# A change to a kernel

A Trainium2 kernel in raw Bass. Each change is traced through the code before it is run; then its result is given, and at the end why.

## The inputs

From the reference program:

~~~python
D_MODEL = 1024
BATCH = 1
SEQ = 1024
DEPTH = 2
GRID_W = 64
CTX_LEN = 256
EPS = 1e-6
ATTN_QBLOCK = 128
ROPE_BASE = 10000.0
MLA_HEADS = 8
MLA_Q_RANK = 384
MLA_KV_RANK = 256
MLA_NOPE = 64
MLA_ROPE = 32
MLA_V = 64
ROPE_PAIRS = MLA_ROPE // 4
MLSTM_HEADS = 4
MLSTM_DH = 128
MLSTM_CONV = 3
MLSTM_CHUNK = 64
GLA_HEADS = 4
GLA_DK = 64
GLA_DV = 128
GLA_GATE_RANK = 16
GLA_TAU = 16.0
GLA_CHUNK = 64
NA_HEADS = 8
NA_DH = 64
NA_KH = 8
NA_KW = 16
BRANCH_A = MLA_HEADS * MLA_V
BRANCH_B = MLSTM_HEADS * MLSTM_DH
BRANCH_C = GLA_HEADS * GLA_DV
BRANCH_D = NA_HEADS * NA_DH
EVEN_SPLITS = (MLA_Q_RANK, MLA_KV_RANK, MLA_ROPE, BRANCH_B, BRANCH_B, BRANCH_B, BRANCH_B, 4 * MLSTM_HEADS, BRANCH_A + BRANCH_B)
ODD_SPLITS = (GLA_HEADS * GLA_DK, GLA_HEADS * GLA_DK, BRANCH_C, 2 * GLA_GATE_RANK, BRANCH_D, BRANCH_D, BRANCH_D, BRANCH_C + BRANCH_D)
EVEN_IN = sum(EVEN_SPLITS)
ODD_IN = sum(ODD_SPLITS)
DEPTH_2 = 1
N_MEM = 256
MEM_HEADS = 4
MEM_HEAD_DIM = 128
LRU_BLOCK = 64
def setup_inputs(seed=0):
    out = dict(first_inputs(seed))
    for name, value in second_inputs(seed + 1).items():
        if name != "x":
            out[name + "_2"] = value
    return out
def setup_inputs(seed=0):
    import zlib
    import numpy as np
    out = dict(_drawn_inputs(seed))
    spreads = {}
    factors = {'l0_norm': 5.104,
     'l0_b_mod': 2.871,
     'l0_mla_q_norm': 8.0,
     'l0_mla_w_uq': 4.925,
     'l0_mla_kv_norm': 8.0,
     'l0_mlstm_conv_b': 8.0,
     'l0_mlstm_b_i': 8.0,
     'l0_mlstm_norm': 6.343,
     'l1_norm': 3.585,
     'l1_b_mod': 3.457,
     'l1_gla_norm': 7.071,
     'l1_na_rpb': 8.0,
     'g_mix_2': 2.896,
     'b_gate_2': 23.756,
     'conv_b_2': 2.951,
     'b_rg_a_2': 57.2,
     'b_rg_x_2': 54.913,
     'rel_bias_2': 8.0,
     'g_mem_2': 8.0,
     'g_mlp_2': 4.398}
    for name, (base, spread) in spreads.items():
        noise = np.random.default_rng([zlib.crc32(name.encode()), seed]).standard_normal(out[name].shape)
        drawn = base * np.exp(spread * noise) if base else spread * noise
        out[name] = __import__('jax').numpy.asarray(drawn.astype(out[name].dtype))
    for name, factor in factors.items():
        out[name] = (out[name] * factor).astype(out[name].dtype)
    return out
~~~

## The kernel

This version passes the check below. Parts that the changes do not touch are left out, as marked.

~~~python
import math
from contextlib import ExitStack
import numpy as np
import concourse.bass as bass
from concourse import mybir
F32 = mybir.dt.float32
ALU = mybir.AluOpType
ACT = mybir.ActivationFunctionType
AX = mybir.AxisListType.X
P = 128
D = 1024
KD = D // P
NCTX, NLAT = 256, 1024
T = NCTX + NLAT
# ... lines 15 to 17 left out
WORDS = 51200
KV_WEIGHTS = 7680 + 5120 + 2560 + 1280 + 6400 + 3072
class Memory:
    whole, top = None, 0
# ... lines 22 to 24 left out
    Memory.spent, Memory.spent_by = Memory.sems, Memory.held
    Memory.sems, Memory.held = [], ExitStack()
# ... lines 27 to 31 left out
    Memory.spent, Memory.spent_by = [], None
class Stage:
# ... lines 34 to 40 left out
        Memory.top = self.bottom
        return self.stack.__exit__(*e)
    def sb(self, name, shape, dt=F32):
        words = 1
        for n in shape[1:]:
            words *= n
        a = Memory.whole[0:shape[0], Memory.top:Memory.top + words]
        Memory.top += -(-words // 8) * 8
        assert Memory.top <= WORDS, (self.name, name, Memory.top)
        dims = " ".join(f"d{n}" for n in range(len(shape) - 1))
        return a.rearrange(f"p ({dims}) -> p {dims}", **{f"d{n}": w for n, w in enumerate(shape[1:])})
    def ps(self, name, shape, dt=F32):
        return self.stack.enter_context(self.nc.psum_tensor(f"{self.name}_{name}", shape, dt))
    def sem(self, name):
        self.sems.append(Memory.held.enter_context(self.nc.semaphore(f"{self.name}_{name}")))
        Memory.sems.append(self.sems[-1])
        return self.sems[-1]
    def queue_sem(self, name):
        return Memory.kept.enter_context(self.nc.semaphore(f"{self.name}_{name}"))
    def go_to(self, at):
        assert Memory.top <= at, (Memory.top, at)
        Memory.top = at
# ... lines 63 to 66 left out
def column_sums(nc, bank, acc, ones, tiles):
    for t in tiles:
        last = nc.tensor.matmul(bank[:, t:t + 1], acc[:, t * P:(t + 1) * P], ones[:, 0:1], start=True, stop=True)
    return last
def spread(nc, bank, rcol, ident, tiles):
    for a, t in enumerate(tiles):
        last = nc.tensor.matmul(bank[:, a * P:(a + 1) * P], rcol[:, t:t + 1].broadcast_to([P, P]), ident[:], start=True, stop=True)
    return last
# ... lines 75 to 78 left out
def modulation(nc, name, io, mod, gain, H, rcol, ones, ident, eps):
    NC = NB = 4
    with Stage(nc, name) as s:
# ... lines 82 to 84 left out
        sq, total = s.sb("sq", [P, 2, T]), s.sb("total", [P, T])
# ... lines 86 to 88 left out
        acc = s.ps("acc", [P, 2, 512])
# ... lines 90 to 93 left out
        hsq, added, ssum, rooted = (s.sem(c) for c in ("hsq", "added", "ssum", "rooted"))
        in_sem, zeroed, silued = s.sem("in"), s.sem("zeroed"), s.sem("silued")
        w_ready = [s.sem(f"w_ready{i}") for i in range(NC)]
        mm_done, copied, turned = s.sem("mm_done"), s.sem("copied"), s.sem("turned")
# ... lines 98 to 149 left out
        def _(dve):
            nc.vector.memset(sc[:], 0.0).then_inc(zeroed, 1)
            def add(k):
                dve.wait_ge(hsq, k + 1)
                dve.drain()
                nc.vector.tensor_tensor(total[:], total[:], sq[:, k % 2, :], ALU.add).then_inc(added, 1)
            def copy(c):
                dve.wait_ge(mm_done, c + 1)
                if c >= 2:
                    dve.wait_ge(turned, c - 1)
                nc.vector.tensor_copy(part[:, c % 2, :], acc[:, c % 2, :]).then_inc(copied, 1)
# ... lines 161 to 170 left out
            nc.vector.reciprocal(rcol[:, 0:TT], rcol[:, 0:TT])
# ... lines 172 to 174 left out
            for v in range(2):
                nc.vector.tensor_tensor(mod[:, 0:2 * KD, v], col[:, :, v], b[:, 0:2 * KD], ALU.add)
# ... lines 177 to 183 stand in the diff
        steps += [("up", f + 1, j) for j in range(KD)]
        steps += [("down", f, j) for j in range(KD)]
    NS = len(steps)
    last_up = max(n for n, st in enumerate(steps) if st[0] == "up")
    ups = [sum(1 for st in steps[:n] if st[0] == "up") for n in range(NS + 1)]
    downs = [n - ups[n] for n in range(NS + 1)]
    ends = [(half, j) for half in range(2) for j in range(KD)]
# ... lines 191 to 221 stand in the diff
            for j in range(NS - last_up - NB, KD):
                sp.dma_start(x[:, j, :], io["w_mlp_out"][(3 * KD + j) * P:(3 * KD + j + 1) * P, :]).then_inc(end_ready[j], 16)
            for n, (half, k) in enumerate(ends):
                sp.wait_ge(fin, n + 1)
                sp.dma_start(io["out"][k * P:(k + 1) * P, half * 512:half * 512 + 512],
                             acc[:, k, half * 512:half * 512 + 512]).then_inc(out, 16)
# ... lines 228 to 255 stand in the diff
                    pe.wait_ge(end_ready[j], 16)
                if n < 6:
                    pe.wait_ge(added, downs[NS] - 3 + n // 2)
                else:
                    pe.wait_ge(end_add, n - 5)
                for k in range(KD):
                    if n == 0:
                        pe.wait_ge(squared, 3 * KD + k + 1)
                    last = nc.tensor.matmul(bank(n % 6), x[:, j, k * P:(k + 1) * P], hid[:, 1, k, half * 512:half * 512 + 512],
                                            start=k == 0, stop=k == KD - 1)
                last.then_inc(end_mm, 1)
            def sums_of(half):
                pe.wait_ge(sq_add, (KD - 1) * (half + 1))
                if half == 0:
                    pe.wait_ge(added, downs[NS])
# ... lines 271 to 273 left out
                last.then_inc(ssum, 1)
            def spread_out(half):
                pe.wait_ge(rinvd, half + 1)
                spread(nc, bank(6 + half), rcol, ident, range(4 * half, 4 * half + 4)).then_inc(spreaded, 1)
# ... lines 278 to 283 left out
                end_step(n)
            sums_of(1)
# ... lines 286 to 291 stand in the diff
                    if ups[n] >= 2:
                        act.wait_ge(squared, ups[n] - 1)
                    nc.scalar.activation(ev[:, ups[n] % 2, :], prod[:, n % NB, :], ACT.Relu).then_inc(relued, 1)
            def root(half):
                act.wait_ge(ssum, half + 1)
                nc.scalar.activation(rcol[:, 4 * half:4 * half + 4], bank(7)[:, 0:4], ACT.Sqrt, bias=eps, scale=1.0 / D).then_inc(rooted, 1)
            for n, (half, j) in enumerate(ends):
                act.wait_ge(end_add, n + 1)
                if n == 0:
                    nc.scalar.activation(ev[:, 0, 0:1], eps, ACT.Sqrt)
# ... lines 302 to 304 left out
                nc.scalar.activation(sq[:, j % 2, :] if j else total[:, o:o + 512], acc[:, j, o:o + 512], ACT.Square).then_inc(sqd, 1)
                if n == 9:
                    root(0)
# ... lines 308 to 319 stand in the diff
                    nc.vector.tensor_tensor(hid[:, f % 2, j, :], ev[:, ups[n] % 2, :], ev[:, ups[n] % 2, :],
                                            ALU.mult).then_inc(squared, 1)
                else:
                    dve.wait_ge(mm_done, n + 1)
                    nc.vector.tensor_tensor(acc[:, j, :], prod[:, n % NB, :], acc[:, j, :], ALU.add).then_inc(added, 1)
            def add_square(n):
                half, j = ends[n]
                o = half * 512
                if j:
                    dve.wait_ge(sqd, n + 1)
                    dve.drain()
                    nc.vector.tensor_tensor(total[:, o:o + 512], total[:, o:o + 512], sq[:, j % 2, :], ALU.add).then_inc(sq_add, 1)
            def inverse(half):
                dve.wait_ge(rooted, half + 1)
# ... lines 334 to 340 stand in the diff
            for n, (half, j) in enumerate(ends):
                dve.wait_ge(end_mm, n + 1)
                to = acc[:, j, half * 512:half * 512 + 512]
                nc.vector.tensor_tensor(to, bank(n % 6), to, ALU.add).then_inc(end_add, 1)
                if n:
                    add_square(n - 1)
# ... lines 347 to 350 left out
            add_square(15)
# ... lines 352 to 356 left out
def gemm_tm(nc, name, x, kt, t0, tn, w_dram, n, out_dram):
    with Stage(nc, name) as s:
        w = s.sb("w", [P, kt, n])
        ev = s.sb("ev", [P, 2, n])
        cols = chunks(0, n)
        prod = s.ps("prod", [P, 2, len(cols) * 512])
# ... lines 363 to 391 left out
    def __init__(self, q, keys, vt, out, bias=None):
        self.q, self.keys, self.vt, self.out, self.bias = q, keys, vt, out, bias
# ... lines 394 to 414 left out
def mla_block(nc, name, U, H, io, v_dram, a_dram, n_dram, f_dram, o_dram, mod, gain, rcol, mod1, ones, ident, eps, ahead):
    TILES, CH, evc = mla_stream()
    NT, NCH, NW, NE = len(TILES), len(CH), 7, 2
# ... lines 418 to 440 left out
    scale = 96 ** -0.5
    with Stage(nc, name) as s:
# ... lines 443 to 447 left out
        RING, K, V = 0, 7680, 7680 + 5120
        QS = V + 2560
        LAT = QS + 1280
# ... lines 451 to 456 left out
        lat = part(LAT, 5, T)
        uqw, ukw, uvw = part(WM, 8, 384), part(WM + 3072, 4, 256), part(WM + 4096, 4, 256)
        tab = part(WM + 5120, T)
        sq, rinv = part(K, 2, T), part(K + 2560, T)
        t1, ev = part(V, T), part(V + T, NE, 512)
# ... lines 462 to 467 left out
        banks = s.ps("banks", [P, 8, 512])
# ... lines 469 to 471 left out
        w_ready = [s.sem(f"w_ready{i}") for i in range(NW)]
# ... lines 473 to 475 left out
        misc_in, g_in, g_out, wm_in = (s.queue_sem(c) for c in ("misc_in", "g_in", "g_out", "wm_in"))
        biased, logged, g_max, floored = (s.sem(c) for c in ("biased", "logged", "g_max", "floored"))
        squared, summed, rooted, scaled, roped, kr_mm = (s.sem(c) for c in ("squared", "summed", "rooted", "scaled", "roped", "kr_mm"))
        spreaded, lifted, normed = s.sem("spreaded"), s.sem("lifted"), s.sem("normed")
# ... lines 480 to 486 left out
            def load_w(t):
                if t >= NW:
                    sp.wait_ge(chunked, end_of[t - NW])
                what, j = TILES[t]
                if what == "mod":
                    src = io["l1_w_mod"][j * P:(j + 1) * P, :] if j < 24 else io["l0_w_gate"][(j - 24) * P:(j - 23) * P, :]
                else:
                    src = io["l0_w_in"][l0_row(what, j):l0_row(what, j) + P, :]
                sp.dma_start(w[:, t % NW, :], src).then_inc(w_ready[t % NW], 16)
# ... lines 496 to 974 left out
def mlstm_block(nc, name, U, H, io, v_dram, a_dram, n_dram, f_dram, o_dram, mod, mod1, gain, rcol, ones, ident, eps, ahead, ahead_at):
    DH = 128
    scale = DH ** -0.5
    TILES, CH, fill = mlstm_stream()
    NT, NCH, NW, NO = len(TILES), len(CH), 4, 8
# ... lines 980 to 987 left out
    with Stage(nc, name) as s:
# ... lines 989 to 1001 left out
        EA, EX = s.sb("EA", [P, 3, 2, TT]), s.sb("EX", [P, 2, 3, 2, TT])
# ... lines 1003 to 1008 left out
        total, osq = flat[:, 0:T], flat[:, T:T + 1024].rearrange("p (a t) -> p a t", a=2)
# ... lines 1010 to 1012 left out
        banks = s.ps("banks", [P, 8, 512])
        w_ready = [s.sem(f"w_ready{i}") for i in range(NW)]
# ... lines 1015 to 1020 left out
        sgd, hmd, sqd, ssd, rooted, normed = (s.sem(c) for c in ("sgd", "hmd", "sqd", "ssd", "rooted", "normed"))
        h_in, osqd, added, ssum, rootc = (s.sem(c) for c in ("h_in", "osqd", "added", "ssum", "rootc"))
# ... lines 1023 to 1027 left out
            def load_w(t):
                if t >= NW:
                    if t - NW < NT:
                        sp.wait_ge(chunked, end_of[t - NW])
                    else:
                        sp.wait_ge(omm, 3 * (t - NW - NT + 1))
                if t < NT:
                    r = l0_row(*TILES[t])
                    src = io["l0_w_in"][r:r + P, :]
                else:
                    src = io["l0_w_out"][(t - NT) * P:(t - NT + 1) * P, :]
                sp.dma_start(w[:, t % NW, :], src).then_inc(w_ready[t % NW], 16)
# ... lines 1040 to 1453 left out
            def add_square(n):
                o, wd = T3[n % 3]
                dve.wait_ge(osqd, n + 1)
                nc.vector.tensor_tensor(total[:, o:o + wd], total[:, o:o + wd], osq[:, n % 2, 0:wd], ALU.add).then_inc(added, 1)
# ... lines 1458 to 1485 left out
def gla_layer(nc, name, U, H, io, nq_dram, nk_dram, nv_dram, z_dram, osum, mod1, gain, rcol, ident):
# ... lines 1487 to 1489 left out
    NT = CH[-1][0] + 1
    NA = end_of[8]
    NW, NP, NE = 3, 4, 2
# ... lines 1493 to 1498 left out
    lat = [n >= 2 for _, n, _ in slots]
    early, NB = range(NA, NA + 2), NA + 2
# ... lines 1501 to 1503 left out
    with Stage(nc, name) as s:
# ... lines 1505 to 1520 left out
        ev = s.sb("ev", [P, NE, 512])
# ... lines 1522 to 1524 left out
        prod = s.ps("prod", [P, NP, 512])
        const_in, zeroed = s.sem("const_in"), s.sem("zeroed")
        w_ready = [s.sem(f"w_ready{i}") for i in range(NW)]
        chunked, evicted = s.sem("chunked"), s.sem("evicted")
        stored = [s.sem(f"stored{i}") for i in range(NE)]
        spreaded, lifted, normed = s.sem("spreaded"), s.sem("lifted"), s.sem("normed")
# ... lines 1531 to 1548 left out
        def load_w(sp, j):
            if j >= NW:
                sp.wait_ge(chunked, end_of[j - NW])
            sp.dma_start(w[:, j % NW, :], io["l1_w_in"][j * P:(j + 1) * P, :]).then_inc(w_ready[j % NW], 16)
# ... lines 1553 to 1610 left out
        def _(pe):
# ... lines 1612 to 1632 left out
            def outputs(i):
                ch, n, c = slots[i]
                hp, d = chains[ch]
                OU = GL[:, 2 + i % 2, :]
# ... lines 1637 to 1721 left out
        def _(dve):
# ... lines 1723 to 1796 left out
            def state(i):
                ch, n, c = slots[i]
                hp, d = chains[ch]
                OU = GL[:, 2 + i % 2, :]
# ... lines 1801 to 1808 left out
                for h in range(2):
                    r = slice(64 * h, 64 * h + 64)
                    up = OU[r, 256 + h * P:256 + (h + 1) * P]
# ... lines 1812 to 1865 left out
def l2_stream():
    proj = lambda g: [(what, 2 * g + j) for what in ("dq", "dk", "dv") for j in range(2)]
    gates = [("bg", n) for n in range(24)]
# ... lines 1869 to 1881 left out
    for f in fills:
        a, b = first[at], end[at + len(f) - 1]
# ... lines 1884 to 1890 stand in the diff
    chunk_end = {t: end_of[n] for t, n in tile_at.items()}
    NT, NCH = len(TILES), len(CH)
    NW, NE = 4, 3
# ... lines 1894 to 1900 left out
    scale = 64 ** -0.5
    mscale = P ** -0.5
    SUMUP = (50, 54)
    with Stage(nc, name) as s:
        w = s.sb("w", [P, NW, D])
        ev = s.sb("ev", [P, NE, 512])
        yl = s.sb("yl", [P, 6, NLAT])
# ... lines 1908 to 1914 stand in the diff
            n = math.prod(dims)
            names = " ".join(f"d{i}" for i in range(len(dims)))
            return area[:, o:o + n].rearrange(f"p ({names}) -> p {names}", **{f"d{i}": d for i, d in enumerate(dims)})
        ODD, EVEN, BIAS, LATE = 0, 6144, 12288, 12288 + 2560
        qb, kb = [part(b, 2, NLAT) for b in (EVEN, ODD)], [part(b + 2048, 2, NLAT) for b in (EVEN, ODD)]
        vb = [part(b + 4096, 8, 256) for b in (EVEN, ODD)]
        qm = part(ODD, 4, NLAT)
        bias, bias2 = part(BIAS, 8, 256), part(BIAS + 2048, 4, P)
        sco, pr = part(LATE, 2, 2, 256), part(LATE + 512 * 2, 2, 2, 256)
        gt, xc, r, ig, av, tn = (part(ODD + NLAT * i, NLAT) for i in range(6))
        x, g1 = part(LATE, 1032), part(LATE + 1032, NLAT)
# ... lines 1926 to 1933 left out
        oT = part(EVEN, 4, NLAT)
        ob = part(EVEN + 4096, 4, 12, 66)
        cw, cs, ctot = (part(EVEN + 4096 + 3168 + o, 4, n) for o, n in ((0, 12), (48, 12), (96, 4)))
        dm = U[:, :, 0:256]
        ydT = part(EVEN + 4096, 2, NLAT)
        gy = part(ODD, 2, 3, NLAT)
        banks = s.ps("banks", [P, 8, 512])
        r1 = banks[:, 0:2, :]
        prod, S, TR, O = banks[:, 0:2], banks[:, 2:4], banks[:, 4:6], banks[:, 6:8]
        w_ready = [s.sem(f"w_ready{i}") for i in range(NW)]
        chunked, evicted = s.sem("chunked"), s.sem("evicted")
        stored = [s.sem(f"stored{i}") for i in range(NE)]
        const_in, tabled, tab_copied, filled = (s.sem(c) for c in ("const_in", "tabled", "tab_copied", "filled"))
        gn_in, spreaded, unormed = (s.sem(c) for c in ("gn_in", "spreaded", "unormed"))
        lam_exp, lam_done = s.sem("lam_exp"), s.sem("lam_done")
        conved, squared, polyed, rg, sig, gsig, expd, doubled, rooted, lru_done = (
            s.sem(c) for c in ("conved", "squared", "polyed", "rg", "sig", "gsig", "expd", "doubled", "rooted", "lru_done"))
        scored, maxed, exped, normed, trans, copied, pv, oev = (
# ... lines 1952 to 1958 stand in the diff
        y_tr, y_copied, gate_sig, yprod, merged, oprod, oadd = (
            s.sem(c) for c in ("y_tr", "y_copied", "gate_sig", "yprod", "merged", "oprod", "oadd"))
# ... lines 1961 to 1968 left out
        def _(sp):
            def load_w(t):
                if NW <= t:
# ... lines 1972 to 1981 stand in the diff
                    row = {"x": 0, "gt": 6, "dq": 12, "dk": 18, "qm": 24, "bg": 28}
                    if what in row:
                        src = io["w_in"][(row[what] + j) * P:(row[what] + j + 1) * P, :]
                    else:
                        src = io[{"dv": "w_in_v", "mk": "w_mem_k", "mv": "w_mem_v"}[what]][j * P:(j + 1) * P, :]
                elif t < NT + 16:
                    j, half = divmod(t - NT, 2)
                    dst, src = w[:, t % NW, 0:768], io["w_y"][j * P:(j + 1) * P, half * 768:half * 768 + 768]
                else:
                    j = t - NT - 16
                    src = io["w_out"][j * P:(j + 1) * P, :]
                sp.dma_start(dst, src).then_inc(w_ready[t % NW], 16)
            def store(n):
                e, j, o = ev_of[n], CH[n][2], CH[n][3]
                sp.wait_ge(evicted, n + 1)
                sp.dma_start(gates_dram[j * P:(j + 1) * P, o:o + 512], ev[:, e % NE, :]).then_inc(stored[e % NE], 16)
# ... lines 1998 to 2003 stand in the diff
            sp.dma_start(H[:, 0:3, 0:256], io["w_rg_a"].rearrange("p (a c) -> p a c", a=3)).then_inc(const_in, 16)
            sp.dma_start(H[:, 3:6, 0:256], io["w_rg_x"].rearrange("p (a c) -> p a c", a=3)).then_inc(const_in, 16)
            sp.dma_start(bgate[:], io["b_gate"]).then_inc(const_in, 16)
            load_w(2)
            for n in range(NCH):
                t = CH[n][0]
                if n == first_of[t]:
                    load_w(t + NW - 1)
# ... lines 2012 to 2017 left out
            gv = gates_dram.rearrange("(b j p) t -> j p b t", b=3, p=P)
            for j in range(2):
# ... lines 2020 to 2033 stand in the diff
            pool.dma_start(hot, io["rel_hot"]).then_inc(hot_in, 16)
            pool.wait_ge(tab_copied, 3)
            pool.dma_start(dt_dram, res).then_inc(dt_out, 16)
            pool.wait_ge(dt_out, 16)
            for h in range(12):
                pool.dma_start(rep_dram[h:h + 1, :].rearrange("a (q y) -> (a q) y", y=384),
                               dt_dram[h:h + 1, h // 4 * 384:h // 4 * 384 + 384].broadcast_to([P, 384])).then_inc(rep_out, 16)
            pool.wait_ge(rep_out, 16 * 12)
            pool.wait_ge(filled, 1)
            for g in range(2):
                for h in range(4):
                    src = bass.AP(rep_dram.tensor, (4 * g + h) * P * 384 + 127, [[383, P], [1, 256]])
                    pool.dma_start(bias[:, 4 * g + h, :], src).then_inc(bias_in, 16)
# ... lines 2047 to 2050 left out
            for i in range(48):
# ... lines 2052 to 2055 left out
                if g == 0:
                    pool.dma_start(od_dram[u * P:(u + 1) * P, cols], src).then_inc(od_out[i % 4], 16)
# ... lines 2058 to 2073 left out
        def _(pe):
            def chunk(n):
# ... lines 2076 to 2083 left out
                for a in range({"dv": 2, "mv": 2}.get(what, 1)):
                    for k in range(KD):
                        wk = w[:, t % NW, k * P:(k + 1) * P]
                        if what == "dv":
# ... lines 2088 to 2091 left out
                            lat = U[:, k, NCTX:T]
# ... lines 2093 to 2229 left out
            def branch_products(n):
# ... lines 2231 to 2233 left out
                if half == 0:
                    for tt in (t, t + 1):
                        pe.wait_ge(w_ready[tt % NW], 16 * (tt // NW + 1))
                if n == 0:
                    pe.wait_ge(evicted, NCH)
                if n >= 2:
                    pe.wait_ge(merged, n - 1)
                wl, wo = w[:, t % NW, :], w[:, (t + 1) % NW, :]
                bk = 3 * (n % 2)
                for k in range(6):
                    nc.tensor.matmul(banks[:, bk, :], wl[:, k * P:(k + 1) * P], yl[:, k, o:o + 512], start=k == 0, stop=k == 5)
# ... lines 2245 to 2249 left out
                    last = nc.tensor.matmul(banks[:, bk + 1, :], wo[:, 512 + k * P:512 + (k + 1) * P], ydT[:, k, o:o + 512],
                                            start=k == 0, stop=k == 1)
# ... lines 2252 to 2278 stand in the diff
                t, what, j, o = CH[n]
                act.wait_ge(chunked, n + 1)
                src = prod[:, n % 2, :]
# ... lines 2282 to 2285 left out
                elif what == "gt":
# ... lines 2287 to 2321 left out
            def recurrence(i):
# ... lines 2323 to 2325 left out
                nc.scalar.activation(ig, banks[:, 4:6, :].rearrange("p a t -> p (a t)"), ACT.Sigmoid,
                                     bias=par[:, i, 6:7]).then_inc(sig, 1)
# ... lines 2328 to 2344 left out
            def soft(i):
# ... lines 2346 to 2350 left out
                for hh in range(2):
                    if g < 3:
                        last = nc.scalar.activation(pr[:, i % 2, hh, 0:nk], sco[:, i % 2, hh, 0:nk], ACT.Exp,
                                                    bias=osb[:, i % 4, hh, 64:65], scale=1.0, accum_out=osb[:, i % 4, hh, 65:66])
                    else:
                        last = nc.scalar.activation(pr[:, i % 2, hh, :], S[:, i % 2, hh * 256:hh * 256 + 256], ACT.Exp,
                                                    bias=nm[:, i % 2, hh:hh + 1], scale=mscale, accum_out=sums[:, i % 2, hh:hh + 1])
# ... lines 2358 to 2361 left out
            nc.scalar.activation(lam[:, 1, :], lam[:, 1, :], ACT.Exp, scale=-1.0).then_inc(lam_exp, 1)
# ... lines 2363 to 2384 left out
            for j in range(KD):
                act.wait_ge(g_in[j % 2], 16 * (j // 2 + 1))
                for b in range(3):
                    last = nc.scalar.activation(gy[:, j % 2, b, :], gy[:, j % 2, b, :], ACT.Sigmoid,
                                                bias=bgate[:, b * KD + j:b * KD + j + 1])
# ... lines 2390 to 2406 stand in the diff
                l0, e, z, z2, acc = (lam[:, n, :] for n in range(5))
                dve.wait_ge(const_in, 16 * 5)
# ... lines 2409 to 2411 left out
                nc.vector.reciprocal(z, z)
# ... lines 2413 to 2416 left out
                nc.vector.memset(acc, 1.0 / 19)
# ... lines 2418 to 2432 left out
            def table_copy(c):
                o, n = ((0, 512), (512, 512), (1024, 128))[c]
                dve.wait_ge(tabled, c + 1)
                nc.vector.tensor_scalar(res[:, o:o + n], O[0:12, c % 2, 0:n], 8.0, None, ALU.mult).then_inc(tab_copied, 1)
# ... lines 2437 to 2465 left out
            def highest(i):
# ... lines 2467 to 2481 left out
                for hh in range(2):
                    b = bias2[:, 2 * j + hh, :] if g == 2 else bias[:, 4 * g + 2 * j + hh, 256 - nk:256]
                    nc.vector.tensor_tensor_reduce(
                        out=sco[:, i % 2, hh, 0:nk], in0=S[:, hh, 0:nk], in1=b,
                        scale=scale, scalar=-3.0e38, op0=ALU.add, op1=ALU.max, accum_out=mx[:, i % 2, hh:hh + 1])
# ... lines 2487 to 2519 left out
            def combine_rest(c):
# ... lines 2521 to 2534 left out
                nc.vector.reciprocal(ctot, ctot[:])
                dve.drain()
                for t in range(4):
# ... lines 2538 to 2544 stand in the diff
                dve.wait_ge(spreaded, half + 1)
                cols = slice(NCTX + 512 * half, NCTX + 512 * half + 512)
                for kk in range(KD):
                    nc.vector.scalar_tensor_tensor(out=U[:, kk, cols], in0=H[:, kk, cols], scalar=gn[:, 2, kk:kk + 1],
# ... lines 2549 to 2569 left out
            for m in range(4):
                f, half = divmod(m, 2)
                dve.wait_ge(y_tr, m + 1)
                nc.vector.tensor_copy(ydT[:, f, half * 512:half * 512 + 512], O[:, m % 2, :]).then_inc(y_copied, 1)
            for n in range(16):
                j, half = divmod(n, 2)
                o, bk = half * 512, 3 * (n % 2)
                dve.wait_ge(yprod, n + 1)
# ... lines 2578 to 2581 left out
                dve.drain()
                nc.vector.tensor_tensor(g[0], g[0], g[1], ALU.add)
# ... lines 2584 to 2611 stand in the diff
    ws = min(max(r - 4, 0), 8)
    return ws - s0, ws - r + 7
def na_block(nc, name, U, H, io, nq_dram, nk_dram, nv_dram, z_dram, osum, mod1, rcol, ones, ident, eps):
# ... lines 2615 to 2618 left out
    keys = [NCTX + n for n in wide]
# ... lines 2620 to 2628 left out
    NO, NW, GATE0 = 8, 3, 8
    with Stage(nc, name) as s:
# ... lines 2631 to 2634 left out
        gl, gf, gm = s.sb("gl", [P, 4]), s.sb("gf", [P, KD]), s.sb("gm", [P, KD])
# ... lines 2636 to 2650 left out
        total = flat[:, 0:2048].rearrange("p (a t) -> p a t", a=2)
        sq = early[:, 0:2048].rearrange("p (a i t) -> p a i t", a=2, i=2)
        msq = early[:, 3584:3584 + 2048].rearrange("p (k t) -> p k t", k=KD)
        lhs = s.sb("lhs", [97, P])
        banks = s.ps("banks", [P, 8, 512])
# ... lines 2656 to 2659 left out
        w_ready = [s.sem(f"w_ready{i}") for i in range(NW)]
        osqd, osum1, grooted, ginv, zsil, ygla = (
            s.sem(c) for c in ("osqd", "osum1", "grooted", "ginv", "zsil", "ygla"))
# ... lines 2663 to 2666 left out
        omm, oadd, sqd, added, ssum, rooted, msqd, msum, mrooted, minv, mspread = (
# ... lines 2668 to 2675 left out
        def _(sp):
# ... lines 2677 to 2680 left out
            def load_w(j):
                if j >= NW:
                    sp.wait_ge(omm, 2 * (j - NW + 1))
                sp.dma_start(w[:, j % NW, :], io["l1_w_out"][j * P:(j + 1) * P, :]).then_inc(w_ready[j % NW], 16)
# ... lines 2685 to 3051 left out
def lower_layers(nc, io, scratch, H, U, rcol, ones, ident, eps):
    with Stage(nc, "lower") as s:
# ... lines 3054 to 3056 left out
        ahead, ahead_at = [s.sem(f"ahead{i}") for i in range(2)], Memory.top + KV_WEIGHTS
# ... lines 3058 to 3060 left out
        with Stage(nc, "odd") as s1:
# ... lines 3062 to 3065 left out
            na_block(nc, "na", U, H, io, nqd, nkd, nvd, zd, osum[:], mod1, rcol, ones, ident, eps[:])
def program(nc, io, stop=None):
    def scratch(name, shape):
        return nc.dram_tensor(f"scratch_{name}", list(shape), F32, kind="Internal").ap()
    Memory.held, Memory.kept, Memory.sems, Memory.top = ExitStack(), ExitStack(), [], 0
    with Memory.kept, nc.sbuf_tensor("sbuf", [P, WORDS], F32) as whole, \
            Stage(nc, "keep") as s:
        Memory.whole = whole
        H = s.sb("H", [P, KD, T])
        U = s.sb("U", [P, KD, T])
        ones, ident, eps = s.sb("ones", [P, P]), s.sb("ident", [P, P]), s.sb("eps", [P, 1])
# ... lines 3077 to 3086 stand in the diff
def tile_fm(w, mult=2):
    K, M = w.shape
# ... lines 3089 to 3202 left out
    io = {n[3:]: nc.dram_tensor(n, list(v.shape), mybir.dt.from_np(v.dtype), kind="ExternalInput").ap()
          for n, v in arrays.items()}
# ... lines 3205 to 3208 left out
~~~

## The check

Each version is built for the chip and then run in the instruction-level simulator with its race detector on. The run must end, and the outputs must be finite and agree with the reference within bounds. A version can fail by a data race, a semaphore race, a deadlock, NaN or inf, wrong values, a read of memory that it has not written, or a refusal by the build. The simulator fills memory that was never written with NaN and refuses most reads of bytes that still belong to an earlier tile.

## Change 1, to the kernel above

~~~diff
--- before.py
+++ after.py
@@ -177,7 +177,7 @@
             dve.drain()
             for v in range(2):
                 nc.vector.scalar_tensor_tensor(out=gain[:, :, v], in0=mod[:, KD:2 * KD, v], scalar=1.0, in1=g[:], op0=ALU.add, op1=ALU.mult)
-def mlp_block(nc, name, U, H, io, rcol, ones, ident, eps):
+def mlp_block(nc, name, U, H, io, rcol, ones, ident, eps, ahead, ahead_at, last_squares):
     NB = 4
     steps = [("up", 0, j) for j in range(KD)]
     for f in range(3):
@@ -191,31 +191,34 @@
     x = U[:, :, NCTX:T]
     acc = H[:, :, NCTX:T]
     with Stage(nc, name) as s:
+        s.go_to(ahead_at)
         w = s.sb("w", [P, NB, KD * P])
-        ev = s.sb("ev", [P, 2, NLAT])
+        ev, total = s.sb("ev", [P, 2, NLAT]), s.sb("total", [P, NLAT])
         hid = s.sb("hid", [P, 2, KD, NLAT])
-        total, sq = s.sb("total", [P, NLAT]), s.sb("sq", [P, 2, 512])
-        g, gf = s.sb("g", [P, KD]), s.sb("gf", [P, KD])
+        sq = s.sb("sq", [P, 2, 512])
+        gf = s.sb("gf", [P, KD])
         prod = s.ps("prod", [P, NB, NLAT])
         bank = lambda n: prod[:, n // 2, (n % 2) * 512:(n % 2) * 512 + 512]
         w_ready = [s.sem(f"w_ready{b}") for b in range(NB)]
         end_ready = [s.sem(f"end_ready{j}") for j in range(KD)]
-        g_in, spreaded, normed = s.sem("g_in"), s.sem("spreaded"), s.sem("normed")
+        g_in, g, spreaded, normed = s.sem("g_in"), s.sb("g", [P, KD]), s.sem("spreaded"), s.sem("normed")
+        tail_add, tail_sq, tail_sum, tail_ssum, tail_root, tail_inv = (
+            s.sem(c) for c in ("tail_add", "tail_sq", "tail_sum", "tail_ssum", "tail_root", "tail_inv"))
         mm_done, relued, squared, added = (s.sem(c) for c in ("mm_done", "relued", "squared", "added"))
         end_mm, end_add, sqd, sq_add, ssum, rooted, rinvd, fin, out = (
             s.sem(c) for c in ("end_mm", "end_add", "sqd", "sq_add", "ssum", "rooted", "rinvd", "fin", "out"))
         block = s.block()
         @block.sync
         def _(sp):
+            sp.dma_start(g[:], io["g_mlp"]).then_inc(g_in, 16)
+            sp.dma_start(gf[:], io["g_final"]).then_inc(g_in, 16)
             for n, (kind, f, j) in enumerate(steps):
-                if n >= NB:
-                    sp.wait_ge(mm_done, n - NB + 1)
+                if n < NB:
+                    continue
+                sp.wait_ge(mm_done, n - NB + 1)
                 rows = slice((f * KD + j) * P, (f * KD + j + 1) * P)
                 src = io["w_mlp_in"][rows, :] if kind == "up" else io["w_mlp_out"][rows, :]
                 sp.dma_start(w[:, n % NB, :], src).then_inc(w_ready[n % NB], 16)
-                if n == 0:
-                    sp.dma_start(g[:], io["g_mlp"]).then_inc(g_in, 16)
-                    sp.dma_start(gf[:], io["g_final"]).then_inc(g_in, 16)
                 if n >= last_up + NB:
                     j = n - last_up - NB
                     sp.dma_start(x[:, j, :], io["w_mlp_out"][(3 * KD + j) * P:(3 * KD + j + 1) * P, :]).then_inc(end_ready[j], 16)
@@ -228,28 +231,45 @@
             sp.wait_ge(out, 16 * 2 * KD)
         @block.tensor
         def _(pe):
-            for half in range(2):
-                spread(nc, bank(6 + half), rcol, ident, range(4 * half, 4 * half + 4)).then_inc(spreaded, 1)
+            def products(n, half):
+                kind, f, j = steps[n]
+                o = half * 512
+                for k in range(KD):
+                    if kind == "up":
+                        if n == 0 and half:
+                            pe.wait_ge(normed, k + 1)
+                        rhs = x[:, k, o:o + 512]
+                    else:
+                        if j == 0 and half == 0:
+                            pe.wait_ge(squared, f * KD + k + 1)
+                        rhs = hid[:, f % 2, k, o:o + 512]
+                    last = nc.tensor.matmul(prod[:, n % NB, o:o + 512], w[:, n % NB, k * P:(k + 1) * P], rhs,
+                                            start=k == 0, stop=k == KD - 1)
+                if half:
+                    last.then_inc(mm_done, 1)
+            pe.wait_ge(ahead[0], 16)
+            products(0, 0)
+            pe.wait_ge(tail_sum, 1)
+            column_sums(nc, bank(6)[:, 0:8], last_squares, ones, range(4)).then_inc(tail_ssum, 1)
+            pe.wait_ge(ahead[1], 16)
+            products(1, 0)
+            pe.wait_ge(tail_inv, 1)
+            spread(nc, bank(7), rcol, ident, range(4, 8)).then_inc(spreaded, 1)
+            products(0, 1)
+            products(1, 1)
             for n, (kind, f, j) in enumerate(steps):
-                pe.wait_ge(w_ready[n % NB], 16 * (n // NB + 1))
-                if n >= NB:
+                if n < 2:
+                    continue
+                if n < NB:
+                    pe.wait_ge(ahead[n], 16)
+                else:
+                    pe.wait_ge(w_ready[n % NB], 16 * (n // NB))
                     if steps[n - NB][0] == "up":
                         pe.wait_ge(relued, ups[n - NB + 1])
                     else:
                         pe.wait_ge(added, downs[n - NB + 1])
-                for o in (0, 512):
-                    for k in range(KD):
-                        if kind == "up":
-                            if n == 0:
-                                pe.wait_ge(normed, o // 512 * KD + k + 1)
-                            rhs = x[:, k, o:o + 512]
-                        else:
-                            if j == 0 and o == 0:
-                                pe.wait_ge(squared, f * KD + k + 1)
-                            rhs = hid[:, f % 2, k, o:o + 512]
-                        last = nc.tensor.matmul(prod[:, n % NB, o:o + 512], w[:, n % NB, k * P:(k + 1) * P], rhs,
-                                                start=k == 0, stop=k == KD - 1)
-                last.then_inc(mm_done, 1)
+                for half in range(2):
+                    products(n, half)
             def end_step(n):
                 half, j = ends[n]
                 if half == 0:
@@ -286,6 +306,10 @@
             spread_out(1)
         @block.scalar
         def _(act):
+            act.wait_ge(tail_add, 1)
+            nc.scalar.activation(sq[:, 0, :], acc[:, KD - 1, 512:1024], ACT.Square).then_inc(tail_sq, 1)
+            act.wait_ge(tail_ssum, 1)
+            nc.scalar.activation(rcol[:, 4:8], bank(6)[:, 0:4], ACT.Sqrt, bias=eps, scale=1.0 / D).then_inc(tail_root, 1)
             for n, (kind, f, j) in enumerate(steps):
                 if kind == "up":
                     act.wait_ge(mm_done, n + 1)
@@ -308,12 +332,16 @@
             root(1)
         @block.vector
         def _(dve):
+            nc.vector.tensor_tensor(acc[:, KD - 1, 512:1024], bank(7), acc[:, KD - 1, 512:1024], ALU.add).then_inc(tail_add, 1)
+            dve.wait_ge(tail_sq, 1)
+            nc.vector.tensor_tensor(last_squares, last_squares, sq[:, 0, :], ALU.add).then_inc(tail_sum, 1)
+            dve.wait_ge(tail_root, 1)
+            nc.vector.reciprocal(rcol[:, 4:8], rcol[:, 4:8]).then_inc(tail_inv, 1)
             dve.wait_ge(g_in, 32)
-            for half in range(2):
-                dve.wait_ge(spreaded, half + 1)
-                for k in range(KD):
-                    nc.vector.scalar_tensor_tensor(out=x[:, k, half * 512:half * 512 + 512], in0=acc[:, k, half * 512:half * 512 + 512],
-                                                   scalar=g[:, k:k + 1], in1=bank(6 + half), op0=ALU.mult, op1=ALU.mult).then_inc(normed, 1)
+            dve.wait_ge(spreaded, 1)
+            for k in range(KD):
+                nc.vector.scalar_tensor_tensor(out=x[:, k, 512:1024], in0=acc[:, k, 512:1024],
+                                               scalar=g[:, k:k + 1], in1=bank(7), op0=ALU.mult, op1=ALU.mult).then_inc(normed, 1)
             for n, (kind, f, j) in enumerate(steps):
                 if kind == "up":
                     dve.wait_ge(relued, ups[n] + 1)
@@ -334,7 +362,7 @@
                 nc.vector.reciprocal(rcol[:, 4 * half:4 * half + 4], rcol[:, 4 * half:4 * half + 4]).then_inc(rinvd, 1)
             def finish(half, k):
                 if k == 0:
-                    dve.wait_ge(spreaded, 3 + half)
+                    dve.wait_ge(spreaded, 2 + half)
                 to = acc[:, k, half * 512:half * 512 + 512]
                 nc.vector.scalar_tensor_tensor(out=to, in0=to, scalar=gf[:, k:k + 1], in1=bank(6 + half), op0=ALU.mult,
                                                op1=ALU.mult).then_inc(fin, 1)
@@ -1884,7 +1912,7 @@
         fill += [range(a + k * (b - a) // 16, a + (k + 1) * (b - a) // 16) for k in range(16)]
         at += len(f)
     return tiles, CH, first, end, fill
-def latent_block(nc, name, U, H, io, gates_dram, od_dram, dt_dram, rep_dram, rcol, ones, ident, eps):
+def latent_block(nc, name, U, H, io, gates_dram, od_dram, dt_dram, rep_dram, rcol, ones, ident, eps, ahead):
     TILES, CH, first_of, end_of, fill = l2_stream()
     units = l2_units()
     tile_at = {t: n for n, t in enumerate(TILES)}
@@ -1908,7 +1936,7 @@
         area = s.sb("area", [P, 12288 + 2560 + 2056])
         par, spc, lam = s.sb("par", [P, 6, 8]), s.sb("spc", [P, 3, 6]), s.sb("lam", [P, 6, 6])
         bgate = s.sb("bgate", [P, 24])
-        gn = s.sb("gn", [P, 3, KD])
+        gn = s.sb("gn", [P, 4, KD])
         small = s.sb("small", [P, 4, 2, 2])
         mx, nm, sums, rinv = (small[:, i] for i in range(4))
         def part(o, *dims):
@@ -1952,7 +1980,9 @@
             s.sem(c) for c in ("scored", "maxed", "exped", "normed", "trans", "copied", "pv", "oev"))
         hot_in, dt_out, rep_out, bias_in, o_in = (s.queue_sem(c) for c in ("hot_in", "dt_out", "rep_out", "bias_in", "o_in"))
         total = prT[:].rearrange("p a t -> p (a t)")
-        osqd, added, ssum, rootc = (s.sem(c) for c in ("osqd", "added", "ssum", "rootc"))
+        osqd, added, ssum, rootc, rinvd = (s.sem(c) for c in ("osqd", "added", "ssum", "rootc", "rinvd"))
+        late_in = [s.sem(f"late_in{j}") for j in range(4)]
+        w_out = [w[:, (NT + 16 + j) % NW, :] if j < 4 else yl[:, j - 4, :] for j in range(KD)]
         od_out = [s.queue_sem(f"od_out{i}") for i in range(4)]
         low_sem, cexp, combined = s.sem("low"), s.sem("cexp"), s.sem("combined")
         g_in = [s.sem(f"g_in{i}") for i in range(2)]
@@ -1972,10 +2002,8 @@
                     before = t - NW
                     if before < NT:
                         sp.wait_ge(chunked, end_of[before])
-                    elif before < NT + 16:
+                    else:
                         sp.wait_ge(yprod, 2 * ((before - NT) // 2 + 1))
-                    else:
-                        sp.wait_ge(oprod, 2 * (before - NT - 16 + 1))
                 dst = w[:, t % NW, :]
                 if t < NT:
                     what, j = TILES[t]
@@ -1998,6 +2026,7 @@
             load_w(0)
             sp.dma_start(gn[:, 0, :], io["final_norm"]).then_inc(gn_in, 16)
             sp.dma_start(gn[:, 1, :], io["g_mix"]).then_inc(gn_in, 16)
+            sp.dma_start(gn[:, 3, :], io["g_mlp"]).then_inc(gn_in, 16)
             sp.dma_start(par[:], io["lru_par"].rearrange("(i p) c -> p i c", p=P)).then_inc(const_in, 16)
             sp.dma_start(lam[:, 0, :], io["lam"]).then_inc(const_in, 16)
             load_w(1)
@@ -2020,14 +2049,19 @@
                 sp.dma_start(gy[:, j], gv[j]).then_inc(g_in[j], 16)
             for j in range(KD):
                 for t in (NT + 2 * j, NT + 2 * j + 1):
-                    if t + NW - 1 < NT + 24:
+                    if t + NW - 1 < NT + 20:
                         load_w(t + NW - 1)
                 if j + 2 < KD:
                     sp.wait_ge(merged, 2 * (j + 1))
                     sp.dma_start(gy[:, j % 2], gv[j + 2]).then_inc(g_in[j % 2], 16)
-            for t in range(NT + 16, NT + 24):
-                if t + NW - 1 < NT + 24:
-                    load_w(t + NW - 1)
+            load_w(NT + 19)
+            sp.wait_ge(yprod, 16)
+            for j in range(4, KD):
+                sp.dma_start(w_out[j], io["w_out"][j * P:(j + 1) * P, :]).then_inc(late_in[j - 4], 16)
+            for j in range(4):
+                sp.wait_ge(oprod, KD + j + 1)
+                n = (NT + 16 + j) % NW
+                sp.dma_start(w_out[j], io["w_mlp_in"][n * P:(n + 1) * P, :]).then_inc(ahead[n], 16)
         @block.gpsimd
         def _(pool):
             pool.dma_start(lhs, io["rel_bias"]).then_inc(hot_in, 16)
@@ -2252,27 +2286,37 @@
                 last.then_inc(yprod, 1)
             for n in range(16):
                 branch_products(n)
+            def half_norm_sums():
+                pe.wait_ge(added, KD - 1)
+                column_sums(nc, banks[:, 2], total, ones, range(4)).then_inc(ssum, 1)
+            def half_norm_spread():
+                pe.wait_ge(rinvd, 1)
+                spread(nc, banks[:, 3], rcol, ident, range(4)).then_inc(spreaded, 1)
             for n in range(16):
-                j, half = divmod(n, 2)
+                half, j = divmod(n, KD)
                 t = NT + 16 + j
-                if half == 0:
+                if half == 0 and j < 4:
                     pe.wait_ge(w_ready[t % NW], 16 * (t // NW + 1))
+                elif half == 0:
+                    pe.wait_ge(late_in[j - 4], 16)
                 if n >= 2:
                     pe.wait_ge(oadd, n - 1)
+                if n == 10:
+                    half_norm_sums()
+                if n == 12:
+                    half_norm_spread()
                 for k in range(KD):
-                    if n < 2:
-                        pe.wait_ge(merged, 2 * k + half + 1)
-                    last = nc.tensor.matmul(O[:, n % 2, :], w[:, t % NW, k * P:(k + 1) * P],
+                    if n == 0:
+                        pe.wait_ge(merged, 2 * k + 1)
+                    if n == KD and k == 0:
+                        pe.wait_ge(merged, 16)
+                    last = nc.tensor.matmul(O[:, n % 2, :], w_out[j][:, k * P:(k + 1) * P],
                                             U[:, k, NCTX + half * 512:NCTX + half * 512 + 512], start=k == 0, stop=k == KD - 1)
                 last.then_inc(oprod, 1)
                 if n == 0:
                     for b in range(2):
                         last = spread(nc, r1[:, b], rcol, ident, range(4 * b, 4 * b + 4))
                     last.then_inc(spreaded, 1)
-            for half in range(2):
-                pe.wait_ge(added, 13 + half)
-                last = column_sums(nc, banks[:, 2], total, ones, range(4 * half, 4 * half + 4))
-            last.then_inc(ssum, 1)
         @block.scalar
         def _(act):
             def evict(n):
@@ -2390,17 +2434,18 @@
                 last.then_inc(gate_sig, 1)
             for e in range(NE):
                 act.wait_ge(stored[e], 16 * sum(1 for i in ev_of.values() if i % NE == e))
-            for n in range(16):
-                j, half = divmod(n, 2)
+            for n in range(15):
+                half, j = divmod(n, KD)
                 act.wait_ge(oadd, n + 1)
                 if n == 0:
                     nc.scalar.activation(lam[:, 0, 0:1], eps, ACT.Sqrt)
-                if n >= 4:
-                    act.wait_ge(added, n - 3)
+                if n >= 3:
+                    act.wait_ge(added, n - 2 - (n - 2) // KD)
                 nc.scalar.activation(ev[:, n % 2, :] if j else total[:, half * 512:half * 512 + 512],
                                      H[:, j, NCTX + half * 512:NCTX + half * 512 + 512], ACT.Square).then_inc(osqd, 1)
-            act.wait_ge(ssum, 1)
-            nc.scalar.activation(rcol[:, 0:8], banks[:, 2, 0:8], ACT.Sqrt, bias=eps, scale=1.0 / D).then_inc(rootc, 1)
+                if n == 9:
+                    act.wait_ge(ssum, 1)
+                    nc.scalar.activation(rcol[:, 0:4], banks[:, 2, 0:4], ACT.Sqrt, bias=eps, scale=1.0 / D).then_inc(rootc, 1)
         @block.vector
         def _(dve):
             def softplus():
@@ -2538,7 +2583,7 @@
                     last = nc.vector.tensor_tensor(dm[:, 4 * c + t, :].rearrange("p (h c) -> p h c", h=4), ob[:, t, 0:4, 0:64],
                                                    ctot[:, t, :].rearrange("p (h o) -> p h o", o=1).broadcast_to([P, 4, 64]), ALU.mult)
                 last.then_inc(combined, 1)
-            dve.wait_ge(gn_in, 32)
+            dve.wait_ge(gn_in, 48)
             nc.vector.tensor_tensor(gn[:, 2, :], gn[:, 0, :], gn[:, 1, :], ALU.mult)
             dve.drain()
             for half in range(2):
@@ -2584,28 +2629,39 @@
                 dve.drain()
                 nc.vector.tensor_tensor(U[:, j, NCTX + o:NCTX + o + 512], g[0], g[2], ALU.add).then_inc(merged, 1)
             def add_square(n):
-                o = n % 2 * 512
-                dve.wait_ge(osqd, n + 1)
-                nc.vector.tensor_tensor(total[:, o:o + 512], total[:, o:o + 512], ev[:, n % 2, :], ALU.add).then_inc(added, 1)
+                half, j = divmod(n, KD)
+                if j:
+                    o = half * 512
+                    dve.wait_ge(osqd, n + 1)
+                    nc.vector.tensor_tensor(total[:, o:o + 512], total[:, o:o + 512], ev[:, n % 2, :], ALU.add).then_inc(added, 1)
             def rescale(n):
-                j, half = divmod(n, 2)
+                half, j = divmod(n, KD)
                 to = H[:, j, NCTX + half * 512:NCTX + half * 512 + 512]
                 nc.vector.scalar_tensor_tensor(out=to, in0=to, scalar=gn[:, 0, j:j + 1], in1=r1[:, half, :], op0=ALU.mult, op1=ALU.mult)
+            def half_norm(k):
+                nc.vector.scalar_tensor_tensor(out=U[:, k, NCTX:NCTX + 512], in0=H[:, k, NCTX:NCTX + 512], scalar=gn[:, 3, k:k + 1],
+                                               in1=banks[:, 3, :], op0=ALU.mult, op1=ALU.mult)
             dve.wait_ge(spreaded, 3)
             rescale(0)
-            for n in range(16):
-                j, half = divmod(n, 2)
+            for n in range(15):
+                half, j = divmod(n, KD)
                 dve.drain()
                 dve.wait_ge(oprod, n + 1)
                 to = H[:, j, NCTX + half * 512:NCTX + half * 512 + 512]
                 nc.vector.tensor_tensor(to, O[:, n % 2, :], to, ALU.add).then_inc(oadd, 1)
-                if n + 1 < 16:
-                    rescale(n + 1)
-                if n >= 3:
+                rescale(n + 1)
+                if n:
                     add_square(n - 1)
-            add_square(15)
-            dve.wait_ge(rootc, 1)
-            nc.vector.reciprocal(rcol[:, 0:8], rcol[:, 0:8])
+                if n == 10:
+                    dve.wait_ge(rootc, 1)
+                    nc.vector.reciprocal(rcol[:, 0:4], rcol[:, 0:4]).then_inc(rinvd, 1)
+                if n >= 13:
+                    dve.wait_ge(spreaded, 4)
+                    for k in range(4 * (n - 13), 4 * (n - 12)):
+                        half_norm(k)
+            dve.drain()
+            add_square(14)
+        return total[:, 512:1024]
 NA_UNITS = [(2, 0, 2), (0, 0, 0), (3, 2, 2), (1, 0, 1), (4, 4, 2), (6, 8, 3), (5, 6, 2), (7, 8, 4)]
 NA_FIRST = {0: (0, 0), 1: (0, 2), 2: (0, 4), 3: (8, 12), 4: (8, 14)}
 def na_rows(s0, r):
@@ -3077,10 +3133,11 @@
         rcol = s.sb("rcol", [P, 16])
         lower_layers(nc, io, scratch, H, U, rcol, ones, ident, eps)
         retire_semaphores()
-        latent_block(nc, "lat", U, H, io, scratch("gates", [3 * D, NLAT]), scratch("od", [NLAT, 12 * 66]), scratch("dt", [12, 3 * 384]),
-                     scratch("dtrep", [12, P * 384]), rcol, ones, ident, eps[:])
+        ahead, ahead_at = [s.sem(f"ahead{i}") for i in range(4)], Memory.top
+        last_squares = latent_block(nc, "lat", U, H, io, scratch("gates", [3 * D, NLAT]), scratch("od", [NLAT, 12 * 66]), scratch("dt", [12, 3 * 384]),
+                     scratch("dtrep", [12, P * 384]), rcol, ones, ident, eps[:], ahead)
         free_spent()
-        mlp_block(nc, "mlp", U, H, io, rcol, ones, ident, eps[:])
+        mlp_block(nc, "mlp", U, H, io, rcol, ones, ident, eps[:], ahead, ahead_at, last_squares)
         Memory.held.close()
 def _pad_cols(w, n):
     return np.concatenate([w, np.zeros((w.shape[0], n - w.shape[1]), w.dtype)], 1) if n > w.shape[1] else w
~~~

### Trace

1. Hunks in diff order.
 - `mlp_block` gains `ahead, ahead_at, last_squares`. It has `go_to(ahead_at)`, reordered tiles and six `tail_*` semaphores.
 - SP skips loads for n<4. PE gets `products(n, half)`, with steps 0 and 1 split by half around a tail norm.
 - ACT and DVE get tail instructions. `finish` waits for `spreaded` 2+half.
 - `latent_block`: `gn` has 4 rows, there are new `rinvd`, `late_in[4]` and `w_out`, and `load_w` loses one branch.
 - SP loads w_out tiles 4..7 into `yl` and preloads `w_mlp_in` into `w`.
 - The output loop runs half-major, with norm work in banks 2 and 3. DVE and ACT stop at n=14.
 - `program` makes `ahead` and passes the new values.

2. Do the preloaded weights land where mlp reads them? `ahead_at = Memory.top` is taken before the latent stage, whose first printed tile is `w` [P,4,1024]. The mlp stage goes to the same offset and its first tile is `w` [P,4,1024]. SP writes rows n of `w_mlp_in` to slot n=(NT+16+j)%4, and steps 0..3 are ("up",0,0..3), rows 0..3. The four slots are distinct, each with `ahead[n]` at 16. The overwritten slot held w_out[j], last read by product 8+j, and SP waits `oprod` ≥ 8+j+1. Closed.

3. Latent loads. The loop loads up to NT+18 and then `load_w(NT+19)`. Their `before` values are NT+12..NT+15, so the waits are `yprod` 14, 14, 16, 16. For w_out 4..7 into `yl[:, 0..3]`, the last reader of `yl` is branch product 15, whose PE increment makes `yprod` 16, and SP waits for 16. PE waits `late_in[j-4]` at n=4..7. The gy loads wait `merged` up to 12, which DVE reaches independently of the later loads. No cycle.

4. Output products, n = 8*half + j. At n=0, k needs U half 0 of block k: merge trip 2k gives `merged` 2k+1, as waited. At n=8 the wait is 16. O slot n%2 is guarded by `oadd` ≥ n-1. Spread into r1 (banks 0,1) follows `merged` 15; trip 14 used banks 0..2 and is finished, while trip 15 uses 3..5. Banks 2 and 3 are written at n=10 and n=12, after `merged` 16. Clean.

5. Count of `added`: adds for n=1..7 and 9..14, so after add m the value is m - m//8. ACT at n=3 waits 1, n=9 waits 7, n=10 waits 7, n=11 waits 8, n=14 waits 11. Slot n%2 was last consumed by add n-2, or by add 6 when n=10; all are covered. ACT at n=0 and n=8 writes `total` directly, and add 1 and add 9 wait `osqd` 2 and 10. Each DVE trip starts with a drain, so successive adds to `total` are ordered, and add 14 follows a drain.

6. Could the half norm deadlock? PE at n=10 needs `oadd` 9 and `added` 7; DVE trip 8 gives both. Column sums raise `ssum`. ACT after square 9 (needs `oadd` 10) takes the root. DVE trip 10 waits `oprod` 11, adds, rescales 11, does add 9 (`osqd` 10, issued before the root), then waits `rootc`. PE at n=12 needs `oadd` 11 and `rinvd` 1, both from trip 10. `spreaded` runs 2, 3, 4; DVE trips 13 and 14 wait for 4. They overwrite U half 0, whose last reader is product 7, with `oprod` at 14. rcol 0:4 is rewritten after the n=0 spread, through `ssum`. The chain has no cycle.

7. `gn[:, 3]` is filled by the third gn DMA, and the wait is 48 = 3*16. The source is the same io tensor that mlp copies to a [P,8] tile.

8. The deferred sixteenth add. Product 15 is in O slot 1 = bank 7, and mlp `bank(7)` = prod[:,3,512:1024], also bank 7 if both eight-bank tensors start at bank 0, as filling PSUM forces. acc[:,7,512:] was rescaled at n=14. The mlp DVE reads bank 7 with no wait in the block. Is product 15 complete? The block ending is left out; the earlier mlp began with PE reading rcol from an unsignalled reciprocal in the preceding block, which required a completing boundary between blocks. The same boundary covers PE to DVE.

9. Tail chain: tail_add → ACT square into sq slot 0 → tail_sq → DVE add into last_squares → tail_sum → PE sums in bank 6 → tail_ssum → ACT root to rcol 4:8 → tail_root → reciprocal → tail_inv → spread in bank 7. Before tail_sum PE only needs `ahead[0]`; its products go to bank 0, then bank 2. The sum covers squares 8..14 plus block 7: all eight. DVE norm reads acc[:,7], ordered through the tail_sq return. `products(0,1)` waits `normed` k+1; step 3 later overwrites banks 6 and 7, after `normed` 8 and tail_root.

10. Do mlp tiles overwrite last_squares early? Offsets from ahead_at: w 0, ev 4096, total 6144, hid 7168, sq 23552, gf 24576, g 24584. The latent area spans 11776..28680 and its ODD, EVEN, BIAS and LATE parts are all occupied during attention, so `prT` should be a separate tile, past 28680. Its declaration is left out. No overlap follows from the printed lines.

11. mlp counts: first reload of slot n%4 is at n=4, and PE waits 16*(4//4)=16; n=8 waits 32. SP waits mm_done n-3, and mm_done counts second halves in order 0,1,2. `spreaded` is 1, then 2 and 3 for the ends, matching 2+half.

12. Space in words. Keep: 10240+10240+128+128+8+16=20760. The mlp top is 20760+24592=45352. Latent printed tiles: 28680+48+24+40+24+32+16=28864, so 49624. With prT 1024 and osb 4*2*66=528, if both are separate tiles, 51176 of 51200: 204704 bytes against 204800. The growth is 8 words. The full list is left out, so this stays a small risk, as does the count of the semaphores with about 15 more names.

13. The riskiest access is mlp DVE's unsignalled read of bank 7, closed by the block boundary that the old unsignalled reciprocal already relied on. The rest pairs up in count and address. The forecast is a pass, with residual risk in hidden allocation.

Verdict before the run: it passes the check (chance of passing: 84 in 100).

### Result

The version read memory that it had not written, or went out of bounds.

~~~text
RuntimeError: Attempt to read data for psum tensor mlp_prod (id: 10) accessed memory that's potentially conflicting with
  - lat_banks (line 53, 
~~~

## Trying a fix

The message names a read through `mlp_prod` of PSUM bytes that belong to `lat_banks`; it is cut after `line 53,`. Product 15 of the latent output loop lands in `O[:, 1, :]`, bank 7 of `lat_banks`. The change defers its add into the MLP block, whose first DVE line reads `bank(7)`, that is `prod[:, 3, 512:1024]`, before any MLP instruction writes there. The address is the same, but `prod` is a new tensor, so the check refuses bytes left by the earlier one. The deferred `tail_add` line set it off. `last_squares` crosses the boundary too, but is a view of `Memory.whole`. A repair can give both blocks one PSUM tensor. Allocating it in `program` after `lower_layers` keeps the deferral and leaves no released tensor in use.

~~~diff
--- before.py
+++ after.py
@@ -178,5 +178,5 @@
             for v in range(2):
                 nc.vector.scalar_tensor_tensor(out=gain[:, :, v], in0=mod[:, KD:2 * KD, v], scalar=1.0, in1=g[:], op0=ALU.add, op1=ALU.mult)
-def mlp_block(nc, name, U, H, io, rcol, ones, ident, eps, ahead, ahead_at, last_squares):
+def mlp_block(nc, name, U, H, io, rcol, ones, ident, eps, ahead, ahead_at, last_squares, psum):
     NB = 4
     steps = [("up", 0, j) for j in range(KD)]
@@ -198,5 +198,5 @@
         sq = s.sb("sq", [P, 2, 512])
         gf = s.sb("gf", [P, KD])
-        prod = s.ps("prod", [P, NB, NLAT])
+        prod = psum.rearrange("p (b t) -> p b t", b=NB)
         bank = lambda n: prod[:, n // 2, (n % 2) * 512:(n % 2) * 512 + 512]
         w_ready = [s.sem(f"w_ready{b}") for b in range(NB)]
@@ -1913,5 +1913,5 @@
         at += len(f)
     return tiles, CH, first, end, fill
-def latent_block(nc, name, U, H, io, gates_dram, od_dram, dt_dram, rep_dram, rcol, ones, ident, eps, ahead):
+def latent_block(nc, name, U, H, io, gates_dram, od_dram, dt_dram, rep_dram, rcol, ones, ident, eps, ahead, psum):
     TILES, CH, first_of, end_of, fill = l2_stream()
     units = l2_units()
@@ -1966,5 +1966,5 @@
         ydT = part(EVEN + 4096, 2, NLAT)
         gy = part(ODD, 2, 3, NLAT)
-        banks = s.ps("banks", [P, 8, 512])
+        banks = psum.rearrange("p (b t) -> p b t", b=8)
         r1 = banks[:, 0:2, :]
         prod, S, TR, O = banks[:, 0:2], banks[:, 2:4], banks[:, 4:6], banks[:, 6:8]
@@ -3135,8 +3135,9 @@
         retire_semaphores()
         ahead, ahead_at = [s.sem(f"ahead{i}") for i in range(4)], Memory.top
+        psum = s.ps("psum", [P, 8 * 512])[:, :]
         last_squares = latent_block(nc, "lat", U, H, io, scratch("gates", [3 * D, NLAT]), scratch("od", [NLAT, 12 * 66]), scratch("dt", [12, 3 * 384]),
-                     scratch("dtrep", [12, P * 384]), rcol, ones, ident, eps[:], ahead)
+                     scratch("dtrep", [12, P * 384]), rcol, ones, ident, eps[:], ahead, psum)
         free_spent()
-        mlp_block(nc, "mlp", U, H, io, rcol, ones, ident, eps[:], ahead, ahead_at, last_squares)
+        mlp_block(nc, "mlp", U, H, io, rcol, ones, ident, eps[:], ahead, ahead_at, last_squares, psum)
         Memory.held.close()
 def _pad_cols(w, n):
~~~

Both blocks now view one 4096-word PSUM tensor, so the deferred add reads product 15 through the tensor that wrote it. `O[:, 1, :]` and `bank(7)` both start at word 3584. The lower stages have closed before the allocation, and SBUF and semaphore counts do not change. What remains is a left-out line that needs a tensor handle rather than a view, or a race in the tail that the refusal hid; the printed waits pair up, so a pass is likely. Chance of passing: 84 in 100.

The patched version passed the check.

The run confirms that one shared PSUM tensor lets the deferred add through and that no second fault stops this check; it was not run on a chip. The patch only quiets the check: the instructions, waits and order stay as they were, and both tensors span all eight banks, so the addresses should too. It gives up no part of the change. That `last_squares` is a view of `Memory.whole` rests on the left-out declaration of `prT`, so it is likely.

## Why change 1 failed

The deciding rule is in the stated check: most reads of bytes that still belong to an earlier tile are refused. Before the change the MLP block's printed PSUM reads came after its own writes: the first, in the norm, waited for `spreaded`, and the latent stage added product 15 itself.

The two eight-bank tensors each fill the 16 KiB per partition that the Trainium skill's PSUM page gives. With the block ending, which is left out, completing product 15 first, a chip should read it in either version; the patched run, with the race detector on, bears that order out. So only the checker objects, and the repair satisfies ownership rather than changing data.

The trace in hindsight. Step 8 went wrong. It found the right access and the same physical bank, then asked only whether product 15 was complete. It took an equal address as enough to make the bytes readable, although two separate `s.ps` calls, `banks` and `prod`, stood in the printed code. Step 13 repeats the error by closing its riskiest access on the block boundary. That boundary gives order, which both the failing and the patched version need, but not ownership.

The total 51176 in step 12 is an estimate: the declarations of `prT` and `osb` are not printed, and, as the step says, neither is the full list of tiles. The printed subtotals 20760, 28864, 49624 and 24592 recount correctly, and the `added` and `spreaded` counts in steps 5, 6 and 11 hold.

To carry over. When a change carries a PSUM result across a stage boundary, check under which tensor it was written and under which it is first read. An equal bank address does not satisfy a checker that tracks ownership by tensor.
